# A change to a kernel

A Trainium2 kernel in raw Bass. Each change is traced through the code before it is run; then its result is given, and at the end why.

## The inputs

From the reference program:

~~~python
D_MODEL = 1024
BATCH = 1
SEQ = 512
DEPTH = 1
GRID_W = 64
CTX_LEN = 256
EPS = 1e-6
N_MOD = 6
F32 = jnp.float32
GLA_HEADS = 4
GLA_DK = 128
GLA_DV = 256
GLA_QK = GLA_HEADS * GLA_DK
GLA_V = GLA_HEADS * GLA_DV
GLA_RANK = 16
GLA_TAU = 16.0
GLA_CHUNK = 64
FNET_GROUPS = 4
FNET_WIDTH = D_MODEL
FNET_GROUP_DIM = FNET_WIDTH // FNET_GROUPS
SSD_INNER = 2 * D_MODEL
SSD_HEADDIM = 64
SSD_HEADS = SSD_INNER // SSD_HEADDIM
SSD_GROUPS = 4
SSD_STATE = 128
SSD_CONV = 5
SSD_CONV_DIM = SSD_INNER + 2 * SSD_GROUPS * SSD_STATE
SSD_CHUNK = 64
N_EXPERTS = 16
N_EXPERT_GROUPS = 4
EXPERTS_PER_GROUP = N_EXPERTS // N_EXPERT_GROUPS
TOP_K = 2
D_FF_EXPERT = 512
PROJ_SIZES = (
    GLA_QK,
    GLA_QK,
    GLA_V,
    GLA_V,
    GLA_RANK,
    GLA_RANK,
    FNET_WIDTH,
    SSD_INNER,
    SSD_CONV_DIM,
    SSD_HEADS,
    SSD_HEADS,
    D_MODEL,
    D_MODEL,
    D_MODEL,
)
D_IN_PROJ = sum(PROJ_SIZES)
kernel_name = 'hybrid_gla_fnet_ssd_moe_diffusion_trunk'
~~~

The reference program's inputs, by name, type and shape:

~~~text
x: float32 [1, 512, 1024]
c: float32 [1, 1024]
ctx: float32 [1, 256, 1024]
c_ctx: float32 [1024]
ada_w: float32 [1, 1024, 6144]
ada_b: float32 [1, 6144]
norm1_g: float32 [1, 1024]
norm2_g: float32 [1, 1024]
w_in: float32 [1, 1024, 12384]
gla_a_w: float32 [1, 2, 16, 512]
gla_a_b: float32 [1, 2, 512]
gla_norm_g: float32 [1, 256]
gla_proj: float32 [1, 1024, 1024]
fnet_proj: float32 [1, 1024, 1024]
ssd_conv_w: float32 [1, 5, 3072]
ssd_conv_b: float32 [1, 3072]
ssd_dt_bias: float32 [1, 2, 32]
ssd_a_log: float32 [1, 2, 32]
ssd_d: float32 [1, 32]
ssd_norm_g: float32 [1, 2048]
ssd_proj: float32 [1, 2048, 1024]
w_out: float32 [1, 1024, 1024]
router_w: float32 [1024, 16]
router_b: float32 [16]
exp_w1: float32 [1, 16, 1024, 512]
exp_w3: float32 [1, 16, 1024, 512]
exp_w2: float32 [1, 16, 512, 1024]
final_g: float32 [1024]
~~~

## The kernel

This version passes the check below. Parts that the changes do not touch are left out, as marked.

~~~python
from contextlib import ExitStack
import numpy as np
import concourse.bass as bass
from concourse import mybir
F32 = mybir.dt.float32
BF16 = mybir.dt.bfloat16
I32 = mybir.dt.int32
ALU = mybir.AluOpType
ACT = mybir.ActivationFunctionType
AX = mybir.AxisListType
P = 128
D = 1024
# ... lines 13 to 30 left out
NE, NG, EPG, FF = 16, 4, 4, 512
SIZES = (GQK, GQK, GV, GV, GR, GR, D, SI, SCD, SH, SH, D, D, D)
OFF = [sum(SIZES[:i]) for i in range(len(SIZES) + 1)]
Q0, K0, V0, R0, LR0, _, U0, Z0, X0, DT0, _, GA0, GB0, GC0, D_IN = OFF
# ... lines 35 to 58 left out
SQ, NSQ = spans([("ident", P), ("upto", P), ("from", P), ("ones", P)])
def build(nc, a, out):
    with ExitStack() as ctx:
# ... lines 62 to 81 left out
        ring = [alloc(8 * 512) for _ in range(NS)]
# ... lines 83 to 106 left out
        ident = s_("ident")
# ... lines 108 to 122 left out
        tmpd = [alloc(TT, 2 * SH) for _ in range(2)]
# ... lines 124 to 128 left out
        raw = [alloc(RAW) for _ in range(2)]
# ... lines 130 to 136 left out
        xw = [alloc(GW) for _ in range(2)]
# ... lines 138 to 142 left out
        mm = [alloc(TL, P) for _ in range(NM)]
        S = [alloc(GW) for _ in range(2)]
# ... lines 145 to 179 left out
        st = [alloc(GDV) for _ in range(2)]
# ... lines 181 to 239 left out
        total = alloc(NE)
# ... lines 241 to 258 left out
        wmem = [[alloc(8 * 512) for _ in range(3)], ring,
# ... lines 260 to 280 left out
        def bank(key):
            b, n, _ = place[key]
            return psum[:, b * 512:(b + n) * 512]
        def is_full(key):
            return full[place[key][0]], place[key][2] + 1
        def is_free(key):
            return free[place[key][0]], place[key][2] + 1
        def open_(pe, key, n=1, lo=0, hi=8):
            b = nxt.get((lo, hi), lo)
            if b + n > hi:
                b = lo
            nxt[(lo, hi)] = b + n if b + n < hi else lo
            for o in dict.fromkeys(owner[b:b + n]):
                if o is not None:
                    pe.wait_ge(*is_free(o))
            assert key not in place, key
            place[key] = (b, n, turn[b])
            turn[b] += 1
            owner[b:b + n] = [key] * n
            return bank(key)
# ... lines 301 to 332 left out
        ENG = 3
        def phase_end(eng, n):
            eng.drain().then_inc(S_("phase_done"), 1)
            eng.wait_ge(S_("phase_done"), ENG * n)
        def x_turn(pe, g, m, at):
            pe.wait_ge(S_("xc_ready"), g * 4 + m + 1)
            for half in range(2):
                key = ("xtok", g, m, half)
                ps = open_(pe, key, 1, *at[half])
                for t in range(3):
                    tt = half * 3 + t
                    src = xctx[:, tt * P:(tt + 1) * P] if tt < TC else yT[:, g * 4 + m, (tt - TC) * P:(tt - TC + 1) * P]
                    ins = nc.tensor.transpose(ps[:, t * P:(t + 1) * P], src, ident)
                ins.then_inc(is_full(key)[0], 1)
        def gla_z(pe, h, d):
            key = ("gz", h * 2 + d)
            ps = open_(pe, key, 2, 0, 2)
            for c0, c1 in ((0, T), (T, NT)):
                ins = nc.tensor.matmul(ps[:, c0:c1], aw[LRP[d]:LRP[d] + GR, h * P:(h + 1) * P],
                                       lr2[LRP[d]:LRP[d] + GR, c0:c1],
                                       start=True, stop=True)
            ins.then_inc(is_full(key)[0], 1)
        @block.tensor
        def _(pe):
            mmul = nc.tensor.matmul
            def project_T(slot, m, src, key, nctx=False, lo=0, hi=8):
                ps = open_(pe, key, 2 if nctx else 1, lo, hi)
                for k in range(KD):
                    ins = mmul(ps[:, 0:T], slot[:, k, m * P:(m + 1) * P], src[:, k, C:NT],
                               start=(k == 0), stop=(k == KD - 1))
                if nctx:
                    for k in range(KD):
                        ins = mmul(ps[:, T:T + C], slot[:, k, m * P:(m + 1) * P], src[:, k, 0:C],
                                   start=(k == 0), stop=(k == KD - 1))
                ins.then_inc(is_full(key)[0], 1)
            def project_tok(slot, n, src, t, key, hi=8, made=None):
                ps = open_(pe, key, 1, 0, hi)
                for k in range(KD):
                    if made:
                        pe.wait_ge(S_(made), k + 1)
                    ins = mmul(ps[:, 0:n], src[:, k, t * P:(t + 1) * P], slot[:, k, 0:n],
                               start=(k == 0), stop=(k == KD - 1))
                ins.then_inc(is_full(key)[0], 1)
            def ada_strip(s):
                slot = full_strip(pe, ada_w, s * 512)
                key = ("modrow", s)
                ps = open_(pe, key)
                for half in range(2):
                    for q in range(4):
                        k = half * 4 + q
                        ins = mmul(ps[32 * q:32 * q + 32, :], cpad[:, k, :], slot[:, k, :], start=(half == 0), stop=(half == 1))
                ins.then_inc(is_full(key)[0], 1)
                strip_used(key)
            def mod_part(s):
                pe.wait_ge(*is_free(("modrow", s)))
                if s == 0:
                    pe.wait_ge(S_("parts_made"), 1)
                    open_(pe, ("mod",))
                for m in range(4 * s, 4 * s + 4):
                    ins = mmul(bank(("mod",))[:, 2 * m:2 * m + 2], modrow[:, m * P:(m + 1) * P], parts, start=True, stop=True)
                if s == 3:
                    ins.then_inc(is_full(("mod",))[0], 1)
            def turn_rows(t):
                pe.wait_ge(S_("x_normed"), t + 1)
                for half in range(2):
                    key = ("hx", t, half)
                    ps = open_(pe, key)
                    for i in range(4):
                        k = half * 4 + i
                        ins = nc.tensor.transpose(ps[:, i * P:(i + 1) * P], xs[:, t, k * P:(k + 1) * P], ident)
                    ins.then_inc(is_full(key)[0], 1)
            def spread_pos(t, b):
                ps = open_(pe, ("pos", t), 1, b, b + 1)
                for h in range(2):
                    r = t * P // GRID_W + h
                    ins = mmul(ps[h * GRID_W:(h + 1) * GRID_W, :], ident[0:T // GRID_W, r:r + 1].to_broadcast([T // GRID_W, GRID_W]),
                               row_pos[0:T // GRID_W, :], start=True, stop=True)
                ins.then_inc(is_full(("pos", t))[0], 1)
            pe.wait_ge(S_("consts_in"), 16 * 3)
            spread_pos(0, 5)
# ... lines 413 to 431 stand in the diff
            key = ("small",)
            ps = open_(pe, key, 2)
            for c0, c1, o, made in ((C, NT, 0, "hT_ready"), (0, C, T, "hTc_ready")):
                for k in range(KD):
                    pe.wait_ge(S_(made), k + 1)
                    ins = mmul(ps[0:NSM, o:o + c1 - c0], wsmall[:, k, :], hT[:, k, c0:c1],
                               start=(k == 0), stop=(k == KD - 1))
            ins.then_inc(is_full(key)[0], 1)
            bc = [None]
            def B_part(g, i):
                if i == 0:
                    bc[0] = strip(pe, [(lambda s: s[:, 0:2048].rearrange("p (k n) -> p k n", k=KD)[:, :, 0:P],
                                        w_cols(w_in, B0 + g * SN, SN)),
                                       (lambda s: s[:, 0:2048].rearrange("p (k n) -> p k n", k=KD)[:, :, P:2 * P],
                                        w_cols(w_in, C0 + g * SN, SN))])[:, 0:2048].rearrange("p (k n) -> p k n", k=KD)
                    open_(pe, ("B", g), 2, 2, 4)
                ps = bank(("B", g))
                for q in range(16 * i // 7, 16 * (i + 1) // 7):
                    k, ctx_ = q % KD, q >= KD
                    o, src = (ps[:, T:T + C], hT[:, k, 0:C]) if ctx_ else (ps[:, 0:T], hT[:, k, C:NT])
                    ins = mmul(o, bc[0][:, k, 0:P], src, start=(k == 0), stop=(k == KD - 1))
                if i == 6:
                    ins.then_inc(is_full(("B", g))[0], 1)
            gc = [None]
            def next_part(g, i):
                if g < SG:
                    B_part(g, i)
                    return
                if i == 0:
                    gc[0] = full_strip(pe, w_in, GC0)
                    open_(pe, ("gc", 0), 1, 2, 4)
                for k in range(KD * i // 7, KD * (i + 1) // 7):
                    ins = mmul(bank(("gc", 0))[:, :], gc[0][:, k, 0:P], hT[:, k, C:NT],
                               start=(k == 0), stop=(k == KD - 1))
                if i == 6:
                    ins.then_inc(is_full(("gc", 0))[0], 1)
            def project_C(g):
                project_T(bc[0], 1, hT, ("C", g), lo=0, hi=2)
                strip_used(("C", g))
            for i in range(7):
                B_part(0, i)
                if i == 1:
                    pe.wait_ge(*is_free(("small",)))
                    key = ("dt",)
                    ps = open_(pe, key, 1, 4, 8)
                    for t in range(TT):
                        ins = nc.tensor.transpose(ps[:, t * 64:(t + 1) * 64], dtT[:, t * P:(t + 1) * P],
                                                  ident[0:2 * SH, 0:2 * SH])
                    ins.then_inc(is_full(key)[0], 1)
            project_C(0)
            pe.wait_ge(S_("dta"), 1)
            key = ("acs",)
            ps = open_(pe, key, 2)
            dta = tmpd[0]
            for d in range(2):
                ins = mmul(ps[:, d * 192:(d + 1) * 192], mask[d], dta[:, :, d * SH:(d + 1) * SH], start=True, stop=True)
            ins = mmul(ps[:, 512:512 + TT * 64], ones, dta[:, :, :].rearrange("p t h -> p (t h)"), start=True, stop=True)
            ins.then_inc(is_full(key)[0], 1)
            def acs_turn():
                pe.wait_ge(S_("acs_split"), 1)
                for d in range(2):
                    key = ("acsT", d)
                    ps = open_(pe, key).bitcast(BF16)
                    for t in range(TL):
                        ins = nc.tensor.transpose(ps[0:3 * SH, t * P:(t + 1) * P],
                                                  acs3[:, t, d, :, :].rearrange("p s h -> p (s h)"), identb)
                    ins.then_inc(is_full(key)[0], 1)
            for g in range(SG):
                if g:
                    project_C(g)
                x_at, turn_at, btok_at, cb_at = GROUP_BANKS if g else FIRST_BANKS
                slot = full_strip(pe, w_in, X0 + g * GW)
                for m in range(4):
                    project_T(slot, m, hT, ("x", g, m), True, *x_at[m])
                    strip_used(("x", g, m))
                    if m == 0:
                        pe.wait_ge(S_("BT_ready"), g + 1)
                        for half in range(2):
                            key = ("Btok", g, half)
                            ps = open_(pe, key, 1, *btok_at[half])
                            for t in range(3):
                                tt = half * 3 + t
                                ins = nc.tensor.transpose(ps[:, t * P:(t + 1) * P], BT[:, tt * P:(tt + 1) * P], ident)
# ... lines 515 to 718 left out
            for h in range(GH):
                for d in range(2):
# ... lines 721 to 729 left out
                    for half in range(2):
                        key = ("ekT", n, half)
                        ps = open_(pe, key, 1, 4, 8)
                        for t in range(3):
                            ins = nc.tensor.transpose(ps[:, t * P:(t + 1) * P], ek[:, half * 3 + t, :], ident)
# ... lines 735 to 763 left out
            for m in range(KD):
                key = ("oT", m)
                ps = open_(pe, key)
                for c in range(TL):
                    ins = nc.tensor.transpose(ps[:, c * P:(c + 1) * P], otok[:, c, m * P:(m + 1) * P], ident)
# ... lines 769 to 843 left out
                ins.then_inc(is_full(key)[0], 1)
            for r in range(3):
                pe.wait_ge(*is_free(("Ae", r)))
            for g in range(NG4 + 1):
                key = ("fe", g)
                ps = open_(pe, key)
                o = ps[:, 0:E1] if g < NG4 else ps[0:NG4, 0:E1]
                c = slice(g * C1 + 1, (g + 1) * C1) if g < NG4 else slice(0, NG4 * C1, C1)
                for r in range(2):
                    mmul(o, Ae[:, r, c], Ct[:, r, :], start=(r == 0), stop=False)
                mmul(o, Ae_mid[0:1, c], ct_mid[0:1, :], start=False, stop=True).then_inc(is_full(key)[0], 1)
            for name, c0 in (("g1", 2 * KD), ("g2", 5 * KD)):
                for j in range(2):
                    key = (name, j)
                    ps = open_(pe, key)
                    for i in range(4):
                        m = c0 + j * 4 + i
                        ins = mmul(ps[:, i * P:(i + 1) * P], mod[:, m, 0:1].to_broadcast([P, P]), ident,
                                   start=True, stop=True)
                    ins.then_inc(is_full(key)[0], 1)
            for g in range(NG4):
                pe.wait_ge(*is_free(("fo", g)))
            for g in range(NG4 + 1):
                pe.wait_ge(*is_free(("fe", g)))
            for m in range(KD):
                pe.wait_ge(S_("p_folded"), m // 4 + 1)
                key = ("pb", m)
                ps = open_(pe, key, 2)
                for g in range(NG4):
                    mmul(ps[:, 0:E1], pp[:, m // 4, g, m % 4 * P:(m % 4 + 1) * P], fyE[:, g, :], start=(g == 0), stop=False)
                mmul(ps[:, 0:E1], p0[0:NG4, m * P:(m + 1) * P], fyE0[0:NG4, :], start=False, stop=True)
                for g in range(NG4):
                    ins = mmul(ps[:, 512:512 + E1], pm[:, g, m * P:(m + 1) * P], fyO[:, g, :],
                               start=(g == 0), stop=(g == NG4 - 1))
                ins.then_inc(is_full(key)[0], 1)
            def out_part(slot, j, t):
                project_tok(slot, 512, mT, t, ("wo", j, t), 7, "mT_ready" if j == 0 and t == 0 else None)
            def turn_part(j, t):
                pe.wait_ge(S_("x1_ready"), j * TL + t + 1)
                key = ("x1T", j, t)
                ps = open_(pe, key, 1, 0, 7)
                for i in range(4):
                    k = j * 4 + i
                    ins = nc.tensor.transpose(ps[:, i * P:(i + 1) * P], xr[:, t, k * P:(k + 1) * P], ident)
                ins.then_inc(is_full(key)[0], 1)
            def route(t):
                pe.wait_ge(*is_free(("x1T", 0, t)))
                pe.wait_ge(*is_free(("x1T", 1, t)))
                for k in range(KD):
                    ins = mmul(bank(("route",))[:, t * NE:(t + 1) * NE], x1T[:, k, t * P:(t + 1) * P], rwa[:, k, :],
                               start=(k == 0), stop=(k == KD - 1))
                if t == TL - 1:
                    ins.then_inc(is_full(("route",))[0], 1)
            slot = full_strip(pe, a["w_out"][0], 0)
            for t in range(TL):
                out_part(slot, 0, t)
                if t:
                    turn_part(0, t - 1)
            strip_used(("wo", 0, TL - 1))
            slot = full_strip(pe, a["w_out"][0], 512)
            out_part(slot, 1, 0)
            turn_part(0, TL - 1)
            pe.wait_ge(S_("rw_in"), 16)
            pe.wait_ge(S_("rw_scaled"), 1)
            key = ("route_b",)
            ps = open_(pe, key, 1, 0, 7)
            for k in range(KD):
                ins = mmul(ps[:, 0:NE], mod[:, 3 * KD + k, 0:1].to_broadcast([P, P]), rw[:, k, :],
                           start=(k == 0), stop=(k == KD - 1))
            ins.then_inc(is_full(key)[0], 1)
            open_(pe, ("route",), 1, 7, 8)
            out_part(slot, 1, 1)
            turn_part(1, 0)
            out_part(slot, 1, 2)
            turn_part(1, 1)
            route(0)
            turn_part(1, 2)
            route(1)
            out_part(slot, 1, 3)
            strip_used(("wo", 1, TL - 1))
# ... lines 924 to 938 stand in the diff
            psD = open_(pe, ("D",), 1, 3, 4)
            psH = open_(pe, ("H",), 1, 4, 5)
            def pick_x():
                pe.wait_ge(S_("x1_normed"), TL)
                pe.wait_ge(S_("marked"), 1)
                by_tile = psX[:, :].rearrange("p (n i r q) -> p n i r q", n=2, i=DQ // P, q=NQ)
                for k in range(KD):
                    for t in range(TL):
                        ins = mmul(by_tile[:, :, k % 2, :, k // 2], yo[:, t, k * P:(k + 1) * P],
                                   marks[:, t, :].rearrange("p (n r) -> p n r", n=2),
                                   start=(k == 0 and t == 0), stop=(k == KD - 1 and t == TL - 1))
                ins.then_inc(S_("x_turned"), 2)
            def turn_x():
                for i in range(DQ // P):
                    ins = nc.tensor.transpose(psX[:, i * P:(i + 1) * P], xq[:, i * P:(i + 1) * P], ident)
                ins.then_inc(S_("x_turned"), 1)
            def up(p, j):
                pe.wait_ge(S_("x_ready"), j + 1)
                pe.sem_inc(S_("pe_passed"), 1)
                for k in range(KD):
                    for q in range(NQ):
                        ins = mmul(psU[q * R:(q + 1) * R, 0:2 * HF], XT[:, k % 2, k // 2, :],
                                   w13[p][:, :, k, q * HF:(q + 1) * HF], start=(k == 0), stop=(k == KD - 1))
                ins.then_inc(S_("u_full"), 1)
                if isinstance(j, int) and j == 0:
                    return
                pe.wait_ge(S_("xq_ready"), j + 2)
                pe.sem_inc(S_("pe_passed"), 1)
                turn_x()
            def turn_h(j):
                pe.wait_ge(S_("he_ready"), j + 1)
                pe.sem_inc(S_("pe_passed"), 1)
                nc.tensor.transpose(psH[:, 0:P], hg, ident).then_inc(S_("h_turned"), 1)
            def down(p, j):
                w2 = wmem[p][2].rearrange("p (k n) -> p k n", k=NQ)
                pe.wait_ge(S_("y_ready"), j + 1)
                pe.sem_inc(S_("pe_passed"), 1)
                pe.wait_ge(S_("heT_ready"), j + 1)
                pe.sem_inc(S_("pe_passed"), 1)
                for k in range(NQ):
                    for q in range(NQ):
                        ins = mmul(psD[q * R:(q + 1) * R, 0:DQ], heT[:, k, :],
                                   w2[:, k, q * DQ:(q + 1) * DQ], start=(k == 0), stop=(k == NQ - 1))
                ins.then_inc(S_("down_full"), 1)
            def tile(p, j, p_before):
                turn_h(j - 1)
                up(p, j)
                down(p_before, j - 1)
            def bound(e, least):
                at = first_tile_i[0:1, e:e + 1] if isinstance(e, int) else first_tile_i[0:1, bass.ds(e, 1)]
                return pe.value_load(at, min_val=least, max_val=XTILES)
            def expert(e, p, p_before, arrived):
                lo = bound(e, 2)
                hi = bound(e + 1, 4)
                pe.wait_ge(S_("w_in%d" % p), arrived)
                pe.sem_inc(S_("pe_passed"), 1)
                tile(p, lo, p_before)
                with pe.Fori(lo + 1, hi) as j:
                    tile(p, j, p)
            pick_x()
            pe.wait_ge(S_("tiles_known"), 1)
            hi = bound(1, 2)
            pe.wait_ge(S_("w_in0"), 48)
            up(0, 0)
            with pe.Fori(1, hi) as j:
                tile(0, j, 0)
            with pe.Fori(0, NE // NW) as trio:
                for i in range(NW):
                    p = (i + 1) % NW
                    expert(trio * NW + i + 1, p, i, trio * 48 + (96 if p == 0 else 48))
            n = bound(NE, 2 * NE)
            turn_h(n - 1)
            down(0, n - 1)
        @block.sync
        def _(sp):
            sp.dma_start(col, a["cols"]).then_inc(S_("cols_in"), 16)
            for n, (pieces, _) in enumerate(strips):
                if n >= NS:
                    sp.wait_ge(*strip_over(n - NS))
                for dst, src in pieces:
                    sp.dma_start(dst(ring[n % NS]), src).then_inc(strip_in[n % NS], 16)
                if n == 0:
                    sp.dma_start(row, a["rows"]).then_inc(S_("rows_in"), 16)
            def weights(e, p, names):
                for name in names:
                    src = a[name][0, e] if isinstance(e, int) else a[name][0, bass.ds(e, 1), :, :].rearrange("o r n -> (o r) n")
                    k = FF // P if name == "exp_w2" else KD
                    i = ("exp_w1", "exp_w3", "exp_w2").index(name)
                    sp.dma_start(wmem[p][i].rearrange("p (k n) -> p k n", k=k), src.rearrange("(k p) n -> p k n", p=P))\
                        .then_inc(S_("w_in%d" % p), 16)
            UP, DOWN = ("exp_w1", "exp_w3"), ("exp_w2",)
            def into_ring(n):
                sp.wait_ge(*strip_over(n))
                weights(1, 1, (UP + DOWN)[n % NS:n % NS + 1])
            into_ring(len(strips) - 3)
            sp.wait_ge(S_("mT_ready"), KD)
            weights(0, 0, UP + DOWN)
            weights(2, 2, DOWN)
            into_ring(len(strips) - 2)
            into_ring(len(strips) - 1)
            weights(2, 2, UP[1:])
            sp.wait_ge(*is_full(("route",)))
            weights(2, 2, UP[:1])
            sp.wait_ge(S_("tiles_known"), 1)
            def renew(e, p):
                used = sp.value_load(first_tile_i[0:1, e - 2:e - 1] if isinstance(e, int) else first_tile_i[0:1, bass.ds(e - 2, 1)],
                                     min_val=1, max_val=XTILES)
                sp.wait_ge(S_("u_full"), used)
                weights(e, p, UP)
                sp.wait_ge(S_("down_full"), used)
                weights(e, p, DOWN)
            with sp.Fori(1, NE // NW) as trio:
                for p in range(NW):
                    renew(trio * NW + p, p)
            renew(NE - 1, 0)
            for t in range(TL):
                sp.wait_ge(S_("out_ready"), t + 1)
                sp.dma_start(out[0, t * P:(t + 1) * P, :], yo[:, t, :]).then_inc(S_("out_sent"), 16)
            sp.wait_ge(S_("out_sent"), 16 * TL)
        @block.scalar
        def _(act):
            run = nc.scalar.activation
            n_ = [0]
            def step(ins):
                n_[0] += 1
                ins.then_inc(S_("act_step"), 1)
                act.wait_ge(S_("act_step"), n_[0])
            act.dma_start(sq, a["squares"]).then_inc(S_("consts_in"), 16)
            act.dma_start(self_[0:3 * SH, :], a["sel"]).then_inc(S_("consts_in"), 16)
            for t in range(TC):
                act.dma_start(xs[:, t, :], a["ctx"][0, t * P:(t + 1) * P, :]).then_inc(S_("ctx_in%d" % t), 16)
            act.dma_start(row_pos[0:T // GRID_W, :], a["pos"][0:T:GRID_W, 0:D // 2]).then_inc(S_("consts_in"), 16)
            act.dma_start(col_pos, a["pos"][0:P, D // 2:]).then_inc(S_("col_in"), 16)
            for t in range(TL):
                act.dma_start(xs[:, TC + t, :], a["x"][0, t * P:(t + 1) * P, :]).then_inc(S_("x_in%d" % t), 16)
            act.wait_ge(S_("cols_in"), 16)
            run(c_("c"), c_("c"), ACT.Silu).then_inc(S_("c_act"), 1)
            def rows_out(t):
                for half in range(2):
                    key = ("hx", t, half)
                    act.wait_ge(*is_full(key))
                    run(hT[:, 4 * half:4 * half + 4, t * P:(t + 1) * P], bank(key).rearrange("p (k t) -> p k t", t=P), ACT.Copy)\
                        .then_inc(is_free(key)[0], 1)
            def mod_out(s):
                key = ("modrow", s)
                act.wait_ge(*is_full(key))
                run(modrow[:, s * 512:(s + 1) * 512], bank(key)[:, :], ACT.Copy).then_inc(is_free(key)[0], 1)
            for t in range(TT):
                if t < TC:
                    act.wait_ge(S_("ctx_in%d" % t), 16)
                else:
                    act.wait_ge(S_("x_pos"), t - TC + 1)
                if t:
                    act.wait_ge(S_("x_ss"), t)
# ... lines 1093 to 1103 stand in the diff
                run(hT[:, k, 0:C], hT[:, k, 0:C], ACT.Identity, scale=modA[:, 1, k:k + 1], bias=mod[:, k, 1:2])\
                    .then_inc(S_("hTc_ready"), 1)
            run(nega, r_("a_log"), ACT.Exp).then_inc(S_("nega"), 1)
            key = ("small",)
            act.wait_ge(*is_full(key))
            ps = bank(key)
            run(dtT[:, C:NT], ps[0:2 * SH, 0:T], ACT.Copy)
            run(dtT[:, 0:C], ps[0:2 * SH, T:NT], ACT.Copy)
            run(lr2[2 * SH:NSM, C:NT], ps[2 * SH:NSM, 0:T], ACT.Copy)
            run(lr2[2 * SH:NSM, 0:C], ps[2 * SH:NSM, T:NT], ACT.Copy).then_inc(is_free(key)[0], 1)
            act.wait_ge(S_("dt_negabs"), 1)
            run(tmpd[1], tmpd[1], ACT.Exp).then_inc(S_("dt_exp"), 1)
            act.wait_ge(S_("dt_w"), 1)
            run(wend, dt, ACT.Ln).then_inc(S_("dt_ln"), 1)
            def raw_evac(key, rn):
                if rn >= 2:
                    act.wait_ge(S_("conv_done"), rn - 1)
                act.wait_ge(*is_full(key))
                ps = bank(key)
                dst = raw[rn % 2]
                if key[0] != "C":
                    step(run(dst[:, 2:2 + C], ps[:, T:T + C], ACT.Copy))
                run(dst[:, LAT:LAT + T], ps[:, 0:T], ACT.Copy).then_inc(is_free(key)[0], 1)
            act.wait_ge(S_("raw_zero"), 1)
            raw_evac(("B", 0), 0)
            raw_evac(("C", 0), 1)
            act.wait_ge(S_("acs_out"), 1)
            run(wend, wend, ACT.Exp).then_inc(S_("acs_exps"), 1)
            run(eend, tmpd[1], ACT.Exp).then_inc(S_("acs_exps"), 1)
            for g in range(SG):
                def silu_conv(kind, m, rn):
                    act.wait_ge(S_("conv_done"), rn + 1)
                    if kind == "x":
                        blk = g * 4 + m
                        bias = c_("conv_b")[:, blk:blk + 1]
                        prev = ("xtok", g, m - 1, 1) if m else (("xtok", g - 1, 3, 1) if g else None)
                        if prev:
                            act.wait_ge(*is_full(prev))
                        if blk == 12:
                            act.wait_ge(S_("x_zeroed"), 16)
                        run(xctx, cacc[:, 0:C], ACT.Silu, bias=bias)
                        run(yT[:, blk, :], cacc[:, C + 4:C + 4 + T], ACT.Silu, bias=bias).then_inc(S_("xc_ready"), 1)
                    elif kind == "B":
                        bias = c_("conv_b")[:, 16 + g:17 + g]
                        if g:
                            act.wait_ge(*is_full(("CB", g - 1)))
                        run(BT[:, 0:C], cacc[:, 0:C], ACT.Silu, bias=bias)
                        run(BT[:, C:NT], cacc[:, C + 4:C + 4 + T], ACT.Silu, bias=bias).then_inc(S_("BT_ready"), 1)
                    else:
                        if g:
                            act.wait_ge(*is_full(("off", g - 1, 1, 5)))
                        run(CT, cacc[:, C + 4:C + 4 + T], ACT.Silu, bias=c_("conv_b")[:, 20 + g:21 + g]).then_inc(S_("CT_ready"), 1)
                def xtok_evac(m):
                    if g:
                        act.wait_ge(S_("xw_ready"), g * 10)
                        act.wait_ge(S_("xdt_ready"), g * 2)
                    for half in range(2):
                        key = ("xtok", g, m, half)
                        act.wait_ge(*is_full(key))
                        ps = bank(key)
                        run(xtok[:, half * 3:half * 3 + 3, m * P:(m + 1) * P],
                                 ps[:, 0:3 * P].rearrange("p (t n) -> p t n", t=3), ACT.Copy).then_inc(is_free(key)[0], 1)
                    blk = g * 4 + m
                    run(yT[:, blk, :], yT[:, blk, :], ACT.Identity, scale=d_col[:, blk:blk + 1], bias=0.0)\
                        .then_inc(S_("y_started"), 1)
                if g:
                    act.wait_ge(*is_free(("off", g - 1, 1, 5)))
                    raw_evac(("B", g), g * 6)
                silu_conv("B", 0, g * 6)
                if g:
                    raw_evac(("C", g), g * 6 + 1)
                silu_conv("C", 0, g * 6 + 1)
                for m in range(4):
                    raw_evac(("x", g, m), g * 6 + 2 + m)
                    if m == 0:
                        for half in range(2):
                            key = ("Btok", g, half)
                            act.wait_ge(*is_full(key))
                            if g:
                                act.wait_ge(*is_full(("kv", g - 1, 1, 4)))
# ... lines 1184 to 1414 left out
        def _(dve):
# ... lines 1416 to 1443 left out
            v.tensor_reduce(parts, ident.rearrange("p (q j) -> p j q", j=32)[:, 0:2, :], AX.X, ALU.add).then_inc(S_("parts_made"), 1)
# ... lines 1445 to 1547 left out
            step(v.tensor_copy(identb, ident))
# ... lines 1549 to 1914 left out
            key = ("total",)
            dve.wait_ge(*is_full(key))
            v.tensor_reduce(total, bank(key)[:, 0:TL * NE].rearrange("p (t e) -> p e t", t=TL), AX.X, ALU.add)\
# ... lines 1918 to 1920 left out
            step(v.tensor_tensor(over, total.unsqueeze(2).to_broadcast([P, NE, more]),
# ... lines 1922 to 1926 left out
            key = ("rank",)
# ... lines 1928 to 1996 left out
        def _(pool):
# ... lines 1998 to 2172 left out
~~~

## The check

Each version is built for the chip and then run in the instruction-level simulator with its race detector on. The run must end, and the outputs must be finite and agree with the reference within bounds. A version can fail by a data race, a semaphore race, a deadlock, NaN or inf, wrong values, a read of memory that it has not written, or a refusal by the build. The simulator fills memory that was never written with NaN and refuses most reads of bytes that still belong to an earlier tile.

## Change 1, to the kernel above

~~~diff
--- before.py
+++ after.py
@@ -413,19 +413,24 @@
             spread_pos(1, 7)
             pe.wait_ge(S_("c_padded"), 1)
             turn_rows(0)
+            ada_strip(0)
             turn_rows(1)
-            ada_strip(0)
-            spread_pos(2, 3)
+            spread_pos(2, 2)
             turn_rows(2)
+            spread_pos(3, 4)
             turn_rows(3)
-            mod_part(0)
-            spread_pos(3, 6)
             ada_strip(1)
             turn_rows(4)
+            mod_part(0)
+            turn_rows(5)
+            ada_strip(2)
             mod_part(1)
-            ada_strip(2)
-            turn_rows(5)
             mod_part(2)
+            ps = open_(pe, ("spare",), 1, 0, 1)
+            mmul(ps[:, 0:P], ident, ident, start=True, stop=True).then_inc(is_full(("spare",))[0], 1)
+            for _ in range(8):
+                ins = mmul(ps[:, 0:P], ident, ident, start=True, stop=True)
+            ins.then_inc(is_free(("spare",))[0], 1)
             ada_strip(3)
             mod_part(3)
             pe.wait_ge(S_("small_in"), 16 * 3)
@@ -924,15 +929,21 @@
             route(2)
             turn_part(1, 3)
             route(3)
+            warm = open_(pe, ("warm",), 1, 0, 1)
+            def keep_on(n):
+                for _ in range(n):
+                    mmul(warm[:, 0:P], ident, ident, start=True, stop=True)
+            keep_on(16)
             pe.wait_ge(S_("picked"), 1)
             picks = slot_of.rearrange("p t e -> p (t e)")
-            ps = open_(pe, ("total",), 1, 0, 7)
+            ps = open_(pe, ("total",), 1, 5, 6)
             mmul(ps[:, 0:TL * NE], ones, picks, start=True, stop=True).then_inc(is_full(("total",))[0], 1)
-            ps = open_(pe, ("rank",), 1, 0, 7)
+            ps = open_(pe, ("rank",), 1, 6, 7)
             ins = mmul(ps[:, 0:TL * NE], mask[0], picks, start=True, stop=False)
             for t in range(1, TL):
                 ins = mmul(ps[:, t * NE:TL * NE], ones, picks[:, 0:(TL - t) * NE], start=False, stop=(t == TL - 1))
             ins.then_inc(is_full(("rank",))[0], 1)
+            keep_on(6)
             R = ROWS_A_TILE
             psU = open_(pe, ("U",), 1, 1, 2)
             psX = open_(pe, ("X",), 1, 2, 3)
@@ -1093,11 +1104,14 @@
                 run(junk, xs[:, t, :], ACT.Square, accum_out=small[:, t:t + 1]).then_inc(S_("x_ss"), 1)
                 act.wait_ge(S_("x_var"), t + 1)
                 run(small[:, 16 + t:17 + t], small[:, 8 + t:9 + t], ACT.Sqrt).then_inc(S_("x_std"), 1)
+                if t == 2:
+                    mod_out(0)
+                if t == 5:
+                    mod_out(1)
                 if t:
                     rows_out(t - 1)
-                if t in (2, 4, 5):
-                    mod_out({2: 0, 4: 1, 5: 2}[t])
             rows_out(TT - 1)
+            mod_out(2)
             mod_out(3)
             act.wait_ge(S_("modA1"), 1)
             for k in range(KD):
~~~

### Trace

1. Hunks in order.
 - PE prologue: `ada_strip(0)` moves ahead of `turn_rows(1)`. `spread_pos(2, 3)` becomes bank 2, and `spread_pos(3, 6)` becomes bank 4 and moves ahead of `turn_rows(3)`. `mod_part(0)`, `mod_part(1)`, `ada_strip(2)` and `turn_rows(5)` change places.
 - New key `("spare",)` in bank 0: nine matmuls, with `full` and `free` both raised by PE.
 - PE after `route(3)`: key `("warm",)` in bank 0, `keep_on(16)` and `keep_on(6)`. `("total",)` is fixed to bank 5 and `("rank",)` to bank 6.
 - ACT: `mod_out(0)` and `mod_out(1)` come before `rows_out(t - 1)` at t = 2 and 5. `mod_out(2)` follows `rows_out(TT - 1)`.

2. Bank walk of the prologue, with TC = 2 and TL = 4. The default range is (0, 8).
 - pos0 takes 5, pos1 takes 7, hx0 takes 0 and 1, modrow0 takes 2, hx1 takes 3 and 4.
 - pos2 takes 2 (owner modrow0), hx2 takes 5 and 6 (pos0, empty), pos3 takes 4 (hx1 half 1).
 - hx3 takes 7 and 0 (pos1, hx0 half 0), modrow1 takes 1 (hx0 half 1).
 - hx4 takes 2 and 3 (pos2, hx1 half 0), mod takes 4 (pos3), hx5 takes 5 and 6 (hx2).
 - modrow2 takes 7 (hx3 half 0), spare takes 0 (hx3 half 1), modrow3 takes 0 (spare), small takes 1 and 2 (modrow1, hx4 half 0).
 Each reuse passes `pe.wait_ge(*is_free(o))` inside `open_`, so no write meets a pending reader of the bank.

3. Can pos2 deadlock on modrow0?
 - Its bank is freed by `mod_out(0)` at ACT t = 2. That needs modrow0, which PE issues before hx1, and `x_pos` 1, which comes from pos0.
 - ACT's next need is `rows_out(1)`, which reads hx1. PE issues hx1 before pos2.
 - The old pos2 in bank 3 waited for `rows_out(1)`, at the same ACT trip after the same `x_var` 3. The left-out DVE loop therefore cannot have required pos2 earlier than that. No cycle forms.

4. Middle trips.
 - pos3 waits for hx1 half 1, freed at t = 2. In the old order pos3 waited for hx2, freed at t = 3, so it now comes sooner.
 - ACT t = 3 runs `rows_out(2)`. hx2 needs `x_normed` 3 and pos0's release.
 - ACT t = 4 waits for `x_pos` 3 from pos2, then hx3.
 - ACT t = 5 waits for `x_pos` 4 from pos3, then `mod_out(1)`. PE issues modrow1 after hx3, and its bank was freed at t = 1. Then hx4 follows.
 Each producer stands ahead of its consumer.

5. Last trips.
 - PE issues `mod_part(0)`, needing `free[2]` >= 1 and `parts_made`, and opens bank 4 once pos3 is released. hx5 then needs `x_normed` 6, whose `x_std` 6 ACT signals before `mod_out(1)`.
 - modrow2 needs `free[7]` at 2, from pos1 and then hx3 half 0 at t = 4.
 - `mod_part(1)` needs `free[1]` >= 2, from `mod_out(1)`.
 - ACT runs `rows_out(5)` and then `mod_out(2)`, which meets `mod_part(2)` at `free[7]` >= 3.
 - modrow3 and `mod_out(3)` follow in step on both engines.

6. Does `("mod",)` survive in bank 4 until its `full`? Openings after it land on 5, 6, 7, 0, 0 and then 1–2, none on 4. Its groups are closed ones (`start=True, stop=True`) on disjoint columns. By the Trainium skill's PSUM page, `first_mm` clears bits and not data, so the earlier columns stay. Its turn in bank 4 is 2, after hx1 half 1 and pos3, so the reader waits for `full[4]` >= 3, and three increments come.

7. The old order placed mod in bank 1, so small waited for mod's release. What did that wait also cover?
 - small now reads `hT` under `hT_ready` and `hTc_ready`, one count per k, so its inputs stay guarded.
 - The next user of bank 4 is `("dt",)`, through `open_(pe, key, 1, 4, 8)`, which waits for mod's release. That release previously had to precede small, so nothing later on PE is needed for it.
 - The default pointer after small is 3 in both versions, so `("acs",)` still takes 3 and 4.

8. Spare, counted on bank 0.
 - `full[0]`: hx0 = 1, hx3 = 2, spare = 3, modrow3 = 4, all raised by PE. ACT waits for 4 before reading modrow3, which spare cannot satisfy.
 - `free[0]`: ACT raises 1 and 2. PE waits for 2 before it opens spare, then raises 3 on the ninth matmul. `ada_strip(3)` waits for 3. Two engines raise this semaphore, but each increment is ordered behind the last.
 - The nine matmuls overwrite the same 128 columns. The Trainium skill's TensorE page states that matmuls start and complete in program order, so those writes are ordered. Nobody reads them.
 - `ident` arrived under `consts_in` >= 48. Operands are SBUF, the output is PSUM, and 128 fp32 columns fit one bank.

9. Strips: `ada_strip` is still called 0, 1, 2, 3, so the ring order in `strips` is unchanged. `c_padded` still precedes the first one. `strip_used` takes the same keys; its body is left out.

10. Warm: who holds bank 0 after `route(3)`? `wo`, `x1T` and `route_b` make 17 openings in (0, 7). The pointer's start lies in left-out lines; from 0, bank 0 holds index 14, `("x1T", 1, 2)`, which `route(2)` already waited for. From another start, `open_` still waits for the actual owner. A `wo` release precedes its `x1_ready`, and all `x1T` releases precede `route(3)`. `route_b` needs only its reader, whose line is left out. No printed line makes such a release depend on work behind warm.

11. Is bank 0 used after warm, since warm is never freed? Later openings are 5, 6, then U = 1, X = 2, D = 3, H = 4, while `route` holds 7. No one opens 0 again, so the missing `free` starves nobody, and neither the 16 nor the 6 matmuls touch a bank being read.

12. Total and rank.
 - From the same start, old total and rank fell in 3 and 4, so D and H waited for their readers. From that start those waits go, but total and rank now sit in 5 and 6, which no later opening uses, so there is nothing to protect.
 - DVE finds them through `bank(key)` and `is_full(key)`, and the tensor block fills `place` before the DVE block is written. Rank's accumulation stays contiguous, and `keep_on(6)` clears bits only in bank 0.
 - `picks` is still read under `picked`.

13. ident during the warm loops: `turn_x` and `turn_h` read `ident` later still, so its bytes are live.

14. Forecast: the riskiest new access is modrow3 over spare in bank 0, closed by `open_` waiting for `free[0]` >= 3. Next is pos2 over modrow0, closed by `mod_out(0)` at t = 2. No fault follows from the printed lines, and what remains is in left-out lines, such as the DVE loop and strip helpers. The version should pass.

Verdict before the run: it passes the check (chance of passing: 88 in 100).

### Result

The version passed the check. It also gave the right result on a Trainium2 chip.

## Why change 1 passed

A near version deadlocked:

~~~text
DeadlockException: Deadlock detected!
simulate(): machine quiescent with 36 timeline(s) still parked — deadlock:
  core 0 I-191: parked on SemWait { wait: SyncWait { sync_type: semaphore, id: 108, ant_name: Some("bank0_free"), wait_mode: sem_ge_imm, wait_value: Some(4), wait_reg: None }, receive_overhead_ns: 29 }
  core 0 I-4503: parked on SemWait { wait: SyncWait { sync_type: semaphore, id: 100, ant_name: Some("bank0_full"), wait_mode: sem_ge_imm, wait_value: Some(4), wait_reg: None }, receive_overhead_ns: 0 }
[cut]
~~~

From that version to this one:

~~~diff
--- before.py
+++ after.py
@@ -428,4 +428,5 @@
             mod_part(2)
             ps = open_(pe, ("spare",), 1, 0, 1)
+            mmul(ps[:, 0:P], ident, ident, start=True, stop=True).then_inc(is_full(("spare",))[0], 1)
             for _ in range(8):
                 ins = mmul(ps[:, 0:P], ident, ident, start=True, stop=True)
~~~

The rule comes from the kernel's code: `is_full(key)` and `is_free(key)` ask for `place[key][2] + 1`, a count that `open_` raises at every opening of a bank. Each key placed in bank 0 ahead of a key that is still waited for must therefore give one full and one free increment, even when nobody reads it; `("warm",)`, the last key there, needs neither.

In the prologue bank 0 is opened by `("hx", 0, 0)`, `("hx", 3, 1)`, `("spare",)` and `("modrow", 3)`. `mod_out(3)` waits for full 4. The first spare matmul, with `.then_inc(is_full(("spare",))[0], 1)`, supplies full 3, and `ada_strip(3)` supplies 4. The ninth supplies free 3, which `open_` awaits before modrow3. ACT's copy supplies free 4 for `mod_part(3)`.

The near version lacks only that first matmul. Full stops at 3, so ACT never copies modrow3, and free stops at 3. The message shows both waits: `bank0_full` at 4 (I-4503, likely ACT in `mod_out(3)`) and `bank0_free` at 4 (I-191, likely PE in `mod_part(3)`).

The new prologue order also holds: pos2 over modrow0 in bank 2 waits for `mod_out(0)`, now ahead of `rows_out(1)` at t = 2, and PE issued modrow0 before hx1.

The trace in hindsight. The forecast was right. Step 8 decided it: it counted full 1, 2, 3, 4 and free 1, 2, 3 on bank 0, and named spare's increments as numbers 3. The near message confirms the two waits for 4. Steps 3, 9 and 10 leaned on left-out lines: the DVE loop, the body of `strip_used`, and the start of the (0, 7) pointer with the reader of `route_b`. The simulator pass settles those doubts for the check, and the correct chip result agrees with it.

To carry over. When a filler key is opened in a bank whose waits are computed from a turn count, count its full and its free increment as for any other key, up to the next real user's wait.
